# A change to a kernel

A Trainium2 kernel in raw Bass. Each change is traced through the code before it is run; then its result is given, and at the end why.

## The inputs

From the reference program:

~~~python
D_MODEL = 1024
BATCH = 1
SEQ = 512
DEPTH = 1
N_META = 16
GLA_H = 4
GLA_DK = D_MODEL // 2 // GLA_H
GLA_DV = D_MODEL // GLA_H
GLA_LR = 16
GLA_TAU = 16.0
GLA_CHUNK = 64
DSA_H = 16
DSA_DH = D_MODEL // DSA_H
DSA_Q_LORA = D_MODEL // 4
DSA_KV_LAT = D_MODEL // 8
IDX_H = 8
IDX_D = 64
TOPK_MAX = 256
QBLK = 128
ML_H = 4
ML_DK = D_MODEL // 2 // ML_H
ML_DV = D_MODEL // ML_H
ML_CONV = 4
ML_CHUNK = 64
T5_BUCKETS = 32
T5_MAX_DIST = 128
D_FF = 4 * D_MODEL
EPS = 1e-6
NEG = -1e30
COL_SPLITS = (
    GLA_H * GLA_DK, GLA_H * GLA_DK, GLA_H * GLA_DV, GLA_H * GLA_DV, GLA_LR,
    DSA_Q_LORA, DSA_KV_LAT, IDX_D, IDX_H,
    ML_H * ML_DK, ML_H * ML_DK, ML_H * ML_DV, ML_H * ML_DV, ML_H, ML_H,
    D_MODEL, D_MODEL, D_MODEL,
)
N_COLS = sum(COL_SPLITS)
kernel_name = "hybrid_gla_dsa_mlstm_trunk"
~~~

The reference program's inputs, by name, type and shape:

~~~text
x: float32 [1, 512, 1024]
meta_tokens: float32 [16, 1024]
t5_bias: float32 [32, 16]
g_pre_mix: float32 [1, 1024]
w_in: float32 [1, 1024, 9696]
b_in: float32 [1, 9696]
w_gla_a2: float32 [1, 16, 512]
b_gla_a: float32 [1, 512]
g_gla_head: float32 [1, 256]
w_br_gla: float32 [1, 1024, 1024]
g_dsa_q: float32 [1, 256]
w_dsa_uq: float32 [1, 256, 2048]
w_idx_q: float32 [1, 256, 512]
g_dsa_kv: float32 [1, 128]
w_dsa_uv: float32 [1, 16, 128, 64]
idx_ln_g: float32 [1, 64]
idx_ln_b: float32 [1, 64]
w_br_dsa: float32 [1, 1024, 1024]
ml_conv: float32 [1, 4, 1024]
ml_f_bias: float32 [1, 4]
g_ml_head: float32 [1, 256]
w_br_ml: float32 [1, 1024, 1024]
w_out: float32 [1, 1024, 1024]
g_post_mix: float32 [1, 1024]
g_pre_mlp: float32 [1, 1024]
w_up: float32 [1, 1024, 4096]
w_down: float32 [1, 4096, 1024]
g_post_mlp: float32 [1, 1024]
~~~

## The kernel

This version passes the check below. Parts that the changes do not touch are left out, as marked.

~~~python
import concourse.bass as bass
from concourse import mybir
from contextlib import ExitStack
FP32 = mybir.dt.float32
F32R = mybir.dt.float32r
BF16 = mybir.dt.bfloat16
U32 = mybir.dt.uint32
ACT = mybir.ActivationFunctionType
ALU = mybir.AluOpType
D = 1024
SEQ = 512
META = 16
ALL = META + SEQ
HALF = ALL // 2
P = 128
KT = D // P
QT = SEQ // P
HEADS = 4
DK = D // 2 // HEADS
DV = D // HEADS
DSA_H = 16
IDX_H = 8
TOPK = 128
FF = 4 * D
FT = FF // P
BUCKETS = 32
LINE = 655
LPITCH = 656
EPS = 1e-6
BIG = 1e30
MARK = -3e38
TILE_AT = [0, 112, 240, 368, 496]
TILE_ROWS = [112, 128, 128, 128, META]
TILE_KEYS = [128, 256, 384, 512, ALL]
BIAS_AT = [368, 256, 128, 0]
LEVELS = [64, 32, 16, 8, 4, 2, 1]
FROM = [0, P - META, 2 * P - META, 3 * P - META]
DIAG = [P - META, P, P, P + META]
NRAW = 3
NHL = 4
CH = 1024
PIECE = CH // 4
C_GQ, C_GK, C_GV, C_GR, C_GA = 0, 512, 1024, 2048, 3072
C_CQ, C_CKV, C_IK, C_IW = 3088, 3344, 3472, 3536
C_MQ, C_MK, C_MV, C_MO, C_MI, C_MF = 3544, 4056, 4568, 5592, 6616, 6620
C_GATE = 6624
ROWS = {}
ROW_LIST = []
def _rows():
    at = 0
    for name, n, src in [
        ("gq", 4, "b_in"), ("gk", 4, "b_in"), ("gv", 8, "b_in"), ("gr", 8, "b_in"), ("cq", 2, "b_in"), ("ckv", 1, "b_in"),
        ("ik", 1, "b_in"), ("mq", 4, "b_in"), ("mk", 4, "b_in"), ("mv", 8, "b_in"), ("mo", 8, "b_in"), ("gate", 24, "b_in"),
        ("a2", 4, "b_gla_a"), ("hg", 2, "g_gla_head"),
        ("hm", 2, "g_ml_head"), ("dq", 2, "g_dsa_q"), ("dkv", 1, "g_dsa_kv"), ("ig", 1, "idx_ln_g"),
        ("ib", 1, "idx_ln_b"), ("fb", 1, "ml_f_bias"), ("cv", 32, "ml_conv"),
    ]:
        ROWS[name] = at
        ROW_LIST.append((name, n, src))
        at += n
    return at
NROW = _rows()
COLUMNS = {"gq": C_GQ, "gk": C_GK, "gr": C_GR, "cq": C_CQ, "ckv": C_CKV, "mq": C_MQ, "mk": C_MK,
           "mo": C_MO, "gate": C_GATE}
WIDTHS = {"ig": 64, "ib": 64}
JOINED = {"gq": 24, "cq": 3, "mq": 24}
FOLLOWS = ("gk", "gv", "gr", "ckv", "mk", "mv", "mo")
def row_sources(a, name, count, src):
    if name == "ik":
        return [((0, at), a[src][0:1, c0:c0 + n]) for at, c0, n in JOINT]
    if name == "fb":
        return [((0, 64), a[src][0:1, 0:HEADS])]
    w = WIDTHS.get(name, P)
    if src == "ml_conv":
        return [((0, 0), a[src][0].rearrange("k (t p) -> (k t) p", p=P))]
    if name in FOLLOWS:
        return []
    c0 = COLUMNS.get(name, 0)
    count = JOINED.get(name, count)
    part = a[src][0, c0:c0 + count * w].rearrange("(t p) -> t p", p=w)
    if w == 64:
        return [((0, 0), part), ((0, 64), part)]
    return [((0, 0), part)]
NROWDMA = 20
JOINT = [(0, C_IK, 64), (64, C_MI, HEADS), (64 + HEADS, C_IW, 32 - HEADS), (96, C_MF, HEADS), (96 + HEADS, C_GA, 32 - HEADS)]
SCORE_FILL = {1: ["uq4"], 3: ["uq5"], 5: ["uq6"], 7: ["uq7"], 9: ["uq8", "mo0"], 11: ["uq9"], 13: ["uq10"], 15: ["uq11"],
              17: ["uq12", "mo1"], 19: ["uq13"], 21: ["uq14"], 23: ["uq15", "mo2"]}
TAIL_FILL = ["mo3"]
GROUP_FILL = ["gb2", "gb3", "gb4", "gb5", "gb6", "gb7", "mo4", "mo5", "mo6"]
LAST_FILL = "mo7"
RANKED_EARLY = 11
class Tile:
    def __init__(self, kind, m=P, kt=KT, both=False, rhs="x", off=0, width=P):
        self.kind, self.m, self.kt, self.both, self.rhs, self.off, self.width = kind, m, kt, both, rhs, off, width
def plan():
    chunks, tiles = [], {}
    state = {"done": 0, "slot": 0, "freed": [0, 0]}
    def tile(name, use, new=0, kind="F", **k):
        t = Tile(kind, **k)
        t.chunks = list(use)
        t.slot = state["slot"]
        state["slot"] ^= 1
        t.need = state["freed"][t.slot]
        state["freed"][t.slot] += 1
        t.freed = state["freed"][t.slot]
        state["done"] += 1
        t.val = state["done"]
        tiles[name] = t
        for c in t.chunks[:new]:
            chunks[c]["end"] = t.val
        return t
    def chunk(src, c0, ncol, kt=KT, k0=0):
        chunks.append(dict(src=src, c0=c0, n=ncol, kt=kt, k0=k0, end=None))
        return len(chunks) - 1
    def feature(name, src, c0, m=P, kt=KT, both=False, rhs="x"):
        c = chunk(src, c0, m, kt)
        tile(name, [c], 1, kind="F", m=m, kt=kt, both=both, rhs=rhs, off=0, width=m)
    def turned(name, v):
        tile(f"{name}T{v}", [], 0, kind="T")
    feature("cq0", "w_in", C_CQ)
    state["slot"] = 0
    feature("cq1", "w_in", C_CQ + P)
    tiles["cq1"].need = 0
    feature("ik", "w_in", None, both=True)
    feature("ckv", "w_in", C_CKV, both=True)
    for m in range(2):
        feature(f"gb{m}", "w_in", C_GATE + D + m * P)
    c = chunk("w_idx_q", 0, 512, 2)
    for m in range(4):
        tile(f"iq{m}", [c], int(m == 3), kind="F", m=P, kt=2, both=False, rhs="cq", off=m * P, width=512)
    latents = {}
    def query(h):
        if h // 4 not in latents:
            latents[h // 4] = chunk("w_dsa_uq", h // 4 * 512, 512, 2)
        tile(f"uq{h}", [latents[h // 4]], int(h % 4 == 3), kind="F", m=P, kt=2, both=False, rhs="cq", off=h % 4 * P, width=512)
    def gate(name):
        m = int(name[2:])
        feature(name, "w_in", (C_MO if name[:2] == "mo" else C_GATE + D) + m * P)
    for v in SCORE_FILL:
        for name in SCORE_FILL[v]:
            query(int(name[2:])) if name[:2] == "uq" else gate(name)
    for name in TAIL_FILL:
        gate(name)
    for h in range(4):
        query(h)
    for name in GROUP_FILL:
        gate(name)
    gate(LAST_FILL)
    for m in range(8):
        feature(f"yb{m}", "w_br_dsa", m * P, rhs="y")
    def gla(h):
        feature(f"gq{h}", "w_in", C_GQ + h * DK)
        if h == 1:
            turned("gv0", 0)
        feature(f"gk{h}", "w_in", C_GK + h * DK, both=True)
        if h == 1:
            turned("gv0", 1)
        tile(f"gg{h}", [], 0, kind="G")
    def pairs(name, c0, h):
        for v in range(2):
            feature(f"{name}{2 * h + v}", "w_in", c0 + (2 * h + v) * P)
    def gates(name, c0, m0, m1):
        for m in range(m0, m1):
            feature(f"{name}{m}", "w_in", c0 + m * P)
    def value(name, c0, h, v):
        feature(f"{name}{h}{v}", "w_in", c0 + (2 * h + v) * P, both=True)
    gla(0)
    value("gv", C_GV, 0, 0)
    value("gv", C_GV, 0, 1)
    for h in range(HEADS):
        if h + 1 < HEADS:
            gla(h + 1)
        else:
            gates("ta", C_GATE, 0, 2)
        pairs("gr", C_GR, h)
        if h + 1 < HEADS:
            value("gv", C_GV, h + 1, 0)
            value("gv", C_GV, h + 1, 1)
            turned(f"gv{h + 1}", 0)
            turned(f"gv{h + 1}", 1)
    gates("ta", C_GATE, 2, 8)
    for m in range(8):
        feature(f"ya{m}", "w_br_gla", m * P, rhs="y")
    feature("mq0", "w_in", C_MQ, both=True)
    feature("mk0", "w_in", C_MK, both=True)
    value("mv", C_MV, 0, 0)
    value("mv", C_MV, 0, 1)
    for h in range(HEADS):
        more = h + 1 < HEADS
        if more:
            feature(f"mq{h + 1}", "w_in", C_MQ + (h + 1) * DK, both=True)
        else:
            gates("tc", C_GATE + 2 * D, 0, 1)
        if h == 0:
            turned("mv0", 0)
        turned(f"mv{h}", 1)
        if more:
            feature(f"mk{h + 1}", "w_in", C_MK + (h + 1) * DK, both=True)
            value("mv", C_MV, h + 1, 0)
            turned(f"mv{h + 1}", 0)
            value("mv", C_MV, h + 1, 1)
        else:
            gates("tc", C_GATE + 2 * D, 1, 2)
    gates("tc", C_GATE + 2 * D, 2, 8)
    for m in range(8):
        feature(f"yc{m}", "w_br_ml", m * P, rhs="y")
    for hf in range(2):
        for n in range(4):
            c = chunk("w_out", hf * 512, 512, 2, 2 * n)
            tile(f"out{hf}_{n}", [c], 1, kind="O")
            state["slot"] ^= 1
            state["freed"][tiles[f"out{hf}_{n}"].slot] -= 1
    state["slot"] = 0
    for m in range(FT):
        feature(f"up{m}", "w_up", m * P, rhs="n")
    for hf in range(2):
        for n in range(FT // 2):
            c = chunk("w_down", hf * 512, 512, 2, 2 * n)
            tile(f"down{hf}_{n}", [c], 1, kind="O")
            state["slot"] ^= 1
            state["freed"][tiles[f"down{hf}_{n}"].slot] -= 1
    real, held = [], [None] * NHL
    for n, c in enumerate(chunks):
        if c is None:
            continue
        c["r"] = len(real)
        c["raw"] = c["r"] % NRAW
        c["hl"] = n % NHL
        c["after"] = held[c["hl"]]
        held[c["hl"]] = c["end"]
        real.append(c)
    total = [0] * NRAW
    for c in real:
        total[c["raw"]] += 16 * (len(JOINT) if c["c0"] is None else 1)
        c["load"] = total[c["raw"]]
    return chunks, real, tiles
def build(nc, a, line, scratch, rows, out):
    chunks, real, tl = plan()
    ctx = ExitStack()
    with ctx:
        def sb(name, shape, dt=FP32):
            return ctx.enter_context(nc.sbuf_tensor(name, shape, dt))
        def sem(name):
            return ctx.enter_context(nc.semaphore(name))
        def region(offset, specs):
            with ExitStack() as r:
                if offset:
                    r.enter_context(nc.sbuf_tensor(f"below_{specs[0][0]}", [P, offset // 4], FP32))
                return [r.enter_context(nc.sbuf_tensor(n, sh, dt)) for n, sh, dt in specs]
        wraw = sb("wraw", [P, NRAW, CH])
        whi = sb("whi", [P, NHL, CH], F32R)
        wlo = sb("wlo", [P, NHL, CH], F32R)
        ident = sb("ident", [P, P])
        identb = sb("identb", [P, P], BF16)
# ... lines 255 to 264 left out
        XO = 0
        MIXO = XO + 2 * KT * ALL * 4
        YO = MIXO + KT * SEQ * 4
        LO = YO + DSA_H * SEQ * 4
        PTO = LO + 4 * ALL * 4
        KVO = PTO + (2 * QT + 1) * 2 * P * 4
# ... lines 271 to 279 left out
        hold = nc.dram_tensor("hold", (KT, P, SEQ), FP32).ap()
        (table4,) = region(YO, [("table4", [P, 2, ALL], FP32)])
        QO = KVO + (ALL + QT * P + P) * 4 + QT * ALL * 2 + 3 * 72 * 4 + 2 * P * 4
        SO = QO + DSA_H * SEQ * 4
# ... lines 284 to 298 left out
        AO = YO + 2 * KT * SEQ * 4
# ... lines 300 to 304 left out
        BO = AO + (2 * SEQ * 2 + 2 * ALL + 2 * SEQ + 2 * ALL + 2 * QT * DV + 2 * DV + QT * SEQ + SEQ + 2 * SEQ + SEQ + 2 * SEQ + 2 * P) * 4
# ... lines 306 to 323 left out
        GR = slice(64, 64 + HEADS)
        um = um_[GR, :]
        u, lf, bcum, M, fbias = small[GR, :], lf_[GR, :], bcum_[GR, :], M_[GR, :], fbias_[GR, :]
        NO = XO + 2 * KT * SEQ * 4
        nh, nl = region(NO, [("nh", [P, KT, SEQ], F32R), ("nl", [P, KT, SEQ], F32R)])
        UO = NO + 2 * KT * SEQ * 4
# ... lines 330 to 335 left out
        def gate_store(m):
            return [vh[:, 0, 0:2, :].rearrange("p a b -> p (a b)"), vh[:, 0, 2:4, :].rearrange("p a b -> p (a b)"),
                    kh[:, 0, 0:SEQ], qh[:, 0, :], vT[:, 0, 0:SEQ], vT[:, 1, 0:SEQ], AT[:, 0, :], AT[:, 1, :]][m]
        def Ls(v):
            return L[:, v % 6, :] if v % 6 < 4 else rl[:, v % 6 - 4, :]
        GP = [ctx.enter_context(nc.psum_tensor(f"GP{i}", [P, 1024], FP32)) for i in range(2)]
        PA = [ctx.enter_context(nc.psum_tensor(f"PA{i}", [P, 1024], FP32)) for i in range(2)]
        def bank(i):
            return PA[i // 2][:, (i % 2) * SEQ:(i % 2 + 1) * SEQ]
        def halves(ps, n=P):
            return ps[0:n, :].rearrange("p (a b) -> p a b", a=2)[:, :, 0:HALF]
        def two(t, n=P):
            return t[0:n, 0:ALL].rearrange("p (a b) -> p a b", a=2)
        def accumulators(name, hf, t):
            pair = GP if hf else PA
            return pair[t // 2][:, (t % 2) * SEQ:(t % 2 + 1) * SEQ]
        def cc(name, k=0, n=P):
            return col[0:n, ROWS[name] + k:ROWS[name] + k + 1]
# ... lines 354 to 394 left out
        ROUNDS = TOPK // 8 + 1
        SCORES = (QT - 1) * IDX_H
        WIO = 768
        IWR = slice(64, 96)
        WTO = 704
        GROUPS = QT * NHEADS2 + 1
        TAIL = GROUPS - 1
        def pt_d_after(g):
            return max(g + 1 - 2 * NHEADS2, 0)
        NORM_A = 2 * NHEADS2
        def pt_a_after(g):
            return g + 1 + (g == TAIL)
        def pairs_of(t, g):
            return t.rearrange("p (s n) -> p s n", s=2)[:, :, 0:TILE_ROWS[g // NHEADS2]]
# ... lines 409 to 505 left out
        def _(act):
            n = [0]
            def seq(ins):
                n[0] += 1
                ins.then_inc(act_c, 1)
                act.wait_ge(act_c, n[0])
            def lnexp():
                nc.scalar.preload_act_table_set("natural_log_exp_and_others")
            def inv_root(t, src, width, wait=False, add=True):
                seq(nc.scalar.activation(t, src, ACT.Ln, bias=eps[0:t.shape[0], :] if add else 0.0, scale=1.0 / width))
                return nc.scalar.activation(t, t, ACT.Exp, scale=-0.5)
            def ready(name):
                t = tl[name]
                act.wait_ge(gemm_done, t.val)
                return GP[t.slot]
            def whole(name):
                act.wait_ge(gfree[tl[name].slot], tl[name].freed)
# ... lines 523 to 528 left out
            def input_norm(t):
                src = X[:, t, :] if t < QT else Xm[:, :]
                n_ = src.shape[0]
                act.wait_ge(ld_x[t], 16)
                seq(nc.scalar.activation(junk[0:n_, :], src, ACT.Square, accum_out=ss[0:n_, t:t + 1]))
                inv_root(ss[0:n_, t:t + 1], ss[0:n_, t:t + 1], D, wait=True).then_inc(rs_ok, 1)
            def input_high(t):
                if t == QT:
                    act.wait_ge(xt_ps, KT + 1)
                    nc.scalar.activation(xh[:, :, 0:META], PA[1][:, 0:KT * META].rearrange("p (k m) -> p k m", m=META),
                                         ACT.Copy).then_inc(xh_ok, 1)
                    return
                for hf in range(2):
                    act.wait_ge(xt_ps, 2 * t + hf + 1)
                    nc.scalar.activation(xh[:, 4 * hf:4 * hf + 4, META + t * P:META + (t + 1) * P],
                                         bank(2 * (t % 2) + hf).rearrange("p (f n) -> p f n", n=P), ACT.Copy).then_inc(xh_ok, 1)
# ... lines 545 to 553 left out
            def gate_b(m):
                nc.scalar.activation(mix[:, m, :], ready(f"gb{m}")[:, 0:SEQ], ACT.Identity, bias=cc("gate", 8 + m)).then_inc(gfree[tl[f"gb{m}"].slot], 1)
# ... lines 556 to 580 left out
            def index_query(m):
                nc.scalar.activation(qi[:, m, :], ready(f"iq{m}")[:, 0:SEQ], ACT.Copy, scale=0.125).then_inc(gfree[tl[f"iq{m}"].slot], 1)
# ... lines 583 to 589 left out
            def hold_in(m):
                if m:
                    act.wait_ge(hold_out, 16 * m)
                nc.scalar.activation(stage[:, :], ready(f"mo{m}")[:, 0:SEQ], ACT.Identity, bias=cc("mo", m)).then_inc(gfree[tl[f"mo{m}"].slot], 1)
            def hold_away(m):
                whole(f"mo{m}")
                act.dma_start(hold[m], stage[:, :]).then_inc(hold_out, 16)
            def query(h):
                nc.scalar.activation(qlat[:, h, :], ready(f"uq{h}")[:, 0:SEQ], ACT.Copy, scale=-float(P) ** -0.5).then_inc(gfree[tl[f"uq{h}"].slot], 1)
# ... lines 599 to 625 left out
            def exps(v):
                i = v // DSA_H
                r, w = TILE_ROWS[i] if i < QT else P, TILE_KEYS[i]
                act.wait_ge(lg_mn, v + 1)
                nc.scalar.activation(Ls(v)[0:r, 0:w], Ls(v)[0:r, 0:w], ACT.Exp, bias=low[0:r, v:v + 1], scale=-1.0,
                                     accum_out=psm[0:r, v:v + 1]).then_inc(p_exp, 1)
            def normalised(g):
                i = g // NHEADS2
                r, w = TILE_ROWS[i], TILE_KEYS[i]
                act.wait_ge(rc_ok, g + 1)
                for v in (2 * g, 2 * g + 1):
                    nc.scalar.activation(Ls(v)[0:r, 0:w], Ls(v)[0:r, 0:w], ACT.Copy, scale=prec[0:r, v:v + 1]).then_inc(p_nrm_a, 1)
# ... lines 638 to 690 left out
            def gate_of(h):
                ps = ready(f"gg{h}")
                if h:
                    act.wait_ge(gg_l, h)
                    act.wait_ge(G_ok, h)
                nc.scalar.activation(two(gch), halves(ps), ACT.Abs, bias=cc("a2", h)).then_inc(gg_a, 1)
                act.wait_ge(gg_a, h + 1)
                seq(nc.scalar.activation(gch[:, :], gch[:, :], ACT.Exp, scale=-1.0))
                nc.scalar.activation(gch[:, :], gch[:, :], ACT.Ln, bias=1.0).then_inc(gg_l, 1)
            def level(h, l):
                k = len(LEVELS) * h + l
                act.wait_ge(lv_w, k + 1)
                n_ = SEQ // 2 if LEVELS[l] == 1 else SEQ
                nc.scalar.activation(E[:, 0:n_], E[:, 0:n_], ACT.Exp, scale=1.0 / 16.0).then_inc(lv_e, 1)
# ... lines 705 to 715 left out
            def off_out(h):
                act.wait_ge(od_ps, 3 * h + 1)
                nc.scalar.activation(keysT, bank(0).rearrange("p (t n) -> p t n", t=QT), ACT.Copy).then_inc(od_ev, 1)
            def head_square(k, src):
                nc.scalar.activation(sqo[:, :, :], src, ACT.Square).then_inc(av_sq, 1)
            def head_norm(k):
                act.wait_ge(av_ss, k + 1)
                inv_root(rso[:, :], bank(2), DV).then_inc(av_rs, 1)
            def raw(h, v):
                m = 2 * h + v
                ps = ready(f"gr{m}")
                if h:
                    act.wait_ge(silu_ok, 2 * h)
                nc.scalar.activation(gtmp[:, v, :], ps[:, 0:SEQ], ACT.Identity, bias=cc("gr", m)).then_inc(gfree[tl[f"gr{m}"].slot], 1)
            def sigmoids(h):
                for v in range(2):
                    whole(f"gr{2 * h + v}")
                    if h:
                        act.wait_ge(y_ok, 2 * h)
                    nc.scalar.activation(sgate[:, v, :], gtmp[:, v, :], ACT.Sigmoid).then_inc(sg_ok, 1)
                lnexp()
            def gate_in(name, at, m):
                ps = ready(f"{name}{m}")
                nc.scalar.activation(gate_store(m), ps[:, 0:SEQ], ACT.Identity, bias=cc("gate", at + m)).then_inc(gfree[tl[f"{name}{m}"].slot], 1)
            def gates(name):
                for m in range(KT):
                    whole(f"{name}{m}")
                    nc.scalar.activation(gate_store(m), gate_store(m), ACT.Sigmoid).then_inc(gate_ok, 1)
                lnexp()
            def high_parts(base, h):
                for v in range(2):
                    m = 2 * h + v
                    act.wait_ge(y_ok, base + m + 1)
                    nc.scalar.activation(yh[:, m, :], on[:, v, :], ACT.Copy).then_inc(ms_ok, 1)
            def squared(h):
                act.wait_ge(av_ps, h + 1)
                head_square(h, PA[0][:, :].rearrange("p (a b) -> p a b", a=2))
            def value_in(name, h, v):
                if h:
                    act.wait_ge(gemm_done, tl[f"{name}{h - 1}T{v}"].val)
                t = tl[f"{name}{h}{v}"]
                nc.scalar.activation(two(vT[:, v, :]), halves(ready(f"{name}{h}{v}")), ACT.Identity,
                                     bias=cc(name, 2 * h + v)).then_inc(gfree[t.slot], 1)
            def values_copied(h):
                ps = ready(f"gv{h}T1")
                nc.scalar.activation(vh[:, h % 2, :, P:DV], ps[:, 0:SEQ].rearrange("p (t n) -> p t n", t=QT), ACT.Copy)
                nc.scalar.activation(vm[0:META, h % 2, P:DV], ps[0:META, SEQ:SEQ + P], ACT.Copy).then_inc(gfree[tl[f"gv{h}T1"].slot], 1)
# ... lines 763 to 765 left out
            for h in range(HEADS):
                last = h == HEADS - 1
                level(h, 0)
                if h:
# ... lines 770 to 772 left out
                if h:
                    head_norm(h - 1)
                if last:
                    gate_in("ta", 0, 0)
                level(h, 2)
                if h == 0:
                    values_copied(0)
                if last:
                    gate_in("ta", 0, 1)
                else:
# ... lines 783 to 791 left out
                off(h)
                if last:
                    gate_in("ta", 0, 2)
                off_out(h)
                if not last:
                    value_in("gv", h + 1, 0)
                sigmoids(h)
                if not last:
                    value_in("gv", h + 1, 1)
                if last:
                    gate_in("ta", 0, 3)
                    gate_in("ta", 0, 4)
# ... lines 804 to 820 left out
            def conv_in(h, q):
                k = 2 * h + q
                ps = ready(f"m{'qk'[q]}{h}")
                act.wait_ge(zpad, 1)
                if k:
                    act.wait_ge(cv_ok, k)
                nc.scalar.activation(zc[:, 3:3 + ALL].rearrange("p (a b) -> p a b", a=2), halves(ps), ACT.Identity,
                                     bias=cc(f"m{'qk'[q]}", h)).then_inc(gfree[tl[f"m{'qk'[q]}{h}"].slot], 1)
            def conv_sig(h, q):
                k = 2 * h + q
                act.wait_ge(cv_ok, k + 1)
                if k:
                    act.wait_ge(qk_ok, k)
                nc.scalar.activation(sgc[:, :], cv[:, :], ACT.Sigmoid).then_inc(cs_ok, 1)
            def fetch_maxima(h):
                if h:
                    act.wait_ge(md_ok, h)
                    act.wait_ge(w_ok, 8 * h)
                act.wait_ge(rows_out, 32)
                act.dma_start(Mb[:, :], rows[0, h:h + 1, META:ALL].broadcast_to([P, SEQ])).then_inc(mb_ok, 16)
            def maxima(h):
                if h:
                    act.wait_ge(dn_ok, h)
                act.dma_start(emn[:, :], rows[1, h:h + 1, META:ALL].broadcast_to([P, SEQ])).then_inc(em_in, 16)
                act.wait_ge(mb_ok, 16 * (h + 1))
                act.wait_ge(uT_ok, 2)
                if h:
                    act.wait_ge(at_ok, 5 * h)
                act.wait_ge(md_ok, h + 1)
                nc.scalar.activation(Wt[:, :], Mt[:, :], ACT.Exp, bias=uTt[:, h:h + 1], scale=-1.0).then_inc(w_ok, 1)
            def floor_of(h):
                act.wait_ge(em_in, 16 * (h + 1))
                nc.scalar.activation(emn[:, :], emn[:, :], ACT.Exp).then_inc(em_ok, 1)
            def decay(h, j):
                if j >= 2:
                    act.wait_ge(at_ok, 5 * h + j - 1)
                at, d = FROM[j], DIAG[j]
                nc.scalar.activation(Wd[:, j % 2, 0:d], Md[:, at:at + d], ACT.Exp, bias=uT[:, j, h:h + 1], scale=-1.0).then_inc(w_ok, 1)
                if j < QT - 1:
                    nc.scalar.activation(Wd[:, j % 2, d:SEQ - at], Mb[:, at + d:SEQ], ACT.Exp, bias=uT[:, j, h:h + 1],
                                         scale=-1.0).then_inc(w_ok, 1)
            def fetch_gates(h):
                act.wait_ge(y_ok, 8 + 2 * h)
                act.wait_ge(hold_out, 16 * KT)
                act.dma_start(sgate[:, :, :], hold[2 * h:2 * h + 2].rearrange("v p n -> p v n")).then_inc(ld_mo, 16)
            def out_gate(h, v):
                act.wait_ge(ld_mo, 16 * (h + 1))
                nc.scalar.activation(sgate[:, v, :], sgate[:, v, :], ACT.Sigmoid).then_inc(mo_sig, 1)
# ... lines 869 to 875 left out
            def head_squares(h):
                act.wait_ge(av_ps, HEADS + h + 1)
                nc.scalar.activation(sqo[:, :, :], PA[0][:, :].rearrange("p (a b) -> p a b", a=2), ACT.Square).then_inc(av_sq, 1)
                act.wait_ge(dn_ok, h + 1)
                nc.scalar.activation(gtmp[:, 1, :], gtmp[:, 0, :], ACT.Square, scale=(2 * EPS) ** 0.5).then_inc(dn_sq, 1)
            def head_root(h):
                act.wait_ge(av_ss, HEADS + h + 1)
                inv_root(rso[:, :], bank(2), DV, add=False).then_inc(av_rs, 1)
# ... lines 884 to 932 left out
            def first_half(k, t, src):
                seq(nc.scalar.activation(jk[:, :], src, ACT.Square, accum_out=ssf[:, k, t, 0:1]))
                return nc.scalar.activation(ssf[:, k, t, 0:1], ssf[:, k, t, 0:1], ACT.Identity, bias=eps[:, :], scale=1.0 / D)
            def root(k, t, src):
                seq(nc.scalar.activation(jk[:, :], src, ACT.Square, accum_out=ssf[:, k, t, 1:2]))
                seq(nc.scalar.activation(ssf[:, k, t, 0:1], ssf[:, k, t, 1:2], ACT.Ln, bias=ssf[:, k, t, 0:1], scale=1.0 / D))
                return nc.scalar.activation(ssf[:, k, t, 0:1], ssf[:, k, t, 0:1], ACT.Exp, scale=-0.5)
# ... lines 940 to 942 left out
            def projected(t):
                act.wait_ge(tok_done, t + 1)
                act.wait_ge(h0_ss, t + 1)
                root(0, t, accumulators("out", 1, t)).then_inc(o_ss, 1)
            def high_norm(t):
                for hf in range(2):
                    act.wait_ge(nt_ps, 2 * t + hf + 1)
                    nc.scalar.activation(nh[:, 4 * hf:4 * hf + 4, t * P:(t + 1) * P],
                                         accumulators("out", hf, t).rearrange("p (f n) -> p f n", n=P), ACT.Copy).then_inc(nh_ok, 1)
            def residual(t):
                act.wait_ge(h_ok, 2 * t + 1)
                seq(first_half(1, t, hres[:, t, 0:SEQ]))
                if t == QT - 1:
                    high_norm(t)
                act.wait_ge(h_ok, 2 * t + 2)
                seq(root(1, t, hres[:, t, SEQ:D]))
                nc.scalar.activation(dg[:, t, :], ident[:, :], ACT.Copy, scale=ssf[:, 1, t, 0:1]).then_inc(dg_ok, 1)
# ... lines 960 to 970 left out
            def hidden_high(k):
                act.wait_ge(U_ok, k % FT + 1)
                if k >= 4:
                    act.wait_ge(gemm_done, tl[f"down{(k - 4) // FT}_{(k - 4) % FT // 2}"].val)
                nc.scalar.activation(uh[:, k % 4, :], U[:, k % FT, :], ACT.Copy).then_inc(uh_ok, 1)
# ... lines 976 to 992 left out
        def _(dve):
            n = [0]
            def seq(ins):
                n[0] += 1
                ins.then_inc(dve_c, 1)
                dve.wait_ge(dve_c, n[0])
            def ready(name):
                t = tl[name]
                dve.wait_ge(gemm_done, t.val)
                return GP[t.slot]
            def whole(name):
                dve.wait_ge(gfree[tl[name].slot], tl[name].freed)
            def twice(out_, meta, signal):
                nc.vector.tensor_copy(out_.rearrange("p (a b) -> p a b", a=2),
                                      meta.unsqueeze(1).broadcast_to([meta.shape[0], 2, META])).then_inc(signal, 1)
# ... lines 1008 to 1110 left out
            def ranked_after(g):
                return min(RANKED_EARLY + 2 * g + max(g - 8, 0) // 2, len(rest))
# ... lines 1113 to 1126 left out
            def inverted(g):
                r = TILE_ROWS[g // NHEADS2]
                dve.wait_ge(p_exp, 2 * g + 2)
                nc.vector.reciprocal(prec[0:r, 2 * g:2 * g + 2], psm[0:r, 2 * g:2 * g + 2]).then_inc(rc_ok, 1)
            def normalised(g):
                i = g // NHEADS2
                r, w = TILE_ROWS[i] if i < QT else P, TILE_KEYS[i]
                dve.wait_ge(p_exp, 2 * g + 2)
                seq(nc.vector.reciprocal(prec[0:r, 2 * g:2 * g + 2], psm[0:r, 2 * g:2 * g + 2]))
                for v in (2 * g, 2 * g + 1):
                    ts(Ls(v)[0:r, 0:w], Ls(v)[0:r, 0:w], prec[0:r, v:v + 1], None, ALU.mult).then_inc(p_nrm, 1)
# ... lines 1138 to 1173 left out
            def values(name, h, v):
                ps, c = ready(f"{name}{h}T{v}"), slice(v * P, (v + 1) * P)
                nc.vector.tensor_copy(vh[:, h % 2, :, c], ps[:, 0:SEQ].rearrange("p (t n) -> p t n", t=QT))
                nc.vector.tensor_copy(vm[0:META, h % 2, c], ps[0:META, SEQ:SEQ + P]).then_inc(gfree[tl[f"{name}{h}T{v}"].slot], 1)
            def q_in(h):
                ts(qg[:, h % 2, :, 0:P], ready(f"gq{h}")[:, 0:SEQ].rearrange("p (t n) -> p t n", t=QT), cc("gq", h), DK ** -0.5, ALU.add, ALU.mult).then_inc(gfree[tl[f"gq{h}"].slot], 1)
            def k_in(h):
                ts(two(kh[:, h % 2, :]), halves(ready(f"gk{h}")), cc("gk", h), None, ALU.add).then_inc(gfree[tl[f"gk{h}"].slot], 1)
            def forget(h):
                ps = ready(f"gg{h}")
                g0 = G[:, h % 2, :]
                dve.wait_ge(gg_l, h + 1)
                ts(two(g0), halves(ps), cc("a2", h), 0.0, ALU.add, ALU.min).then_inc(gfree[tl[f"gg{h}"].slot], 1)
            def forget_sums(h):
                g0 = G[:, h % 2, :]
                whole(f"gg{h}")
                seq(tt(gch[:, :], g0, gch[:, :], ALU.subtract))
                nc.vector.tensor_tensor_scan(g0[:, 0:META], ones[:, 0:META], gch[:, 0:META], 0.0, ALU.mult, ALU.add)
                for i in range(QT):
                    s0 = slice(META + i * P, META + (i + 1) * P)
                    ins = nc.vector.tensor_tensor_scan(g0[:, s0], ones[:, :], gch[:, s0], 0.0, ALU.mult, ALU.add)
                ins.then_inc(G_ok, 1)
            def parts(t, B):
                v = t.rearrange("p (n two b) -> p n two b", two=2, b=B)
                return v[:, :, 0, :], v[:, :, 1, :]
            def lv_write(h, l):
                B = LEVELS[l]
                lo_, up = parts(G[:, h % 2, META:ALL], B)
                N = SEQ // (2 * B)
# ... lines 1203 to 1212 left out
            def lv_mul(h, l):
                B = LEVELS[l]
# ... lines 1215 to 1230 left out
            def lv_select(h, l):
# ... lines 1232 to 1237 left out
                if l < len(LEVELS) - 1:
                    B = LEVELS[l]
# ... lines 1240 to 1275 left out
            def sum_squares(k):
                dve.wait_ge(av_sq, k + 1)
                tt(sqo[:, 0, :], sqo[:, 0, :], sqo[:, 1, :], ALU.add).then_inc(sum_sq, 1)
            def scaled(k, gname, src):
                dve.wait_ge(av_rs, k + 1)
                for v in range(2):
                    stt(on[:, v, :], src(v), cc(gname, v), rso[:, :], ALU.mult, ALU.mult).then_inc(on_ok, 1)
            def silus(h):
                for v in range(2):
                    m = 2 * h + v
                    dve.wait_ge(sg_ok, m + 1)
                    tt(sgate[:, v, :], gtmp[:, v, :], sgate[:, v, :], ALU.mult).then_inc(silu_ok, 1)
            def branch_out(base, h):
                dve.wait_ge(on_ok, base + 2 * h + 2)
                for v in range(2):
                    if base:
                        dve.wait_ge(mo_sig, 2 * h + v + 1)
                    else:
                        dve.wait_ge(silu_ok, 2 * h + v + 1)
                    tt(on[:, v, :], on[:, v, :], sgate[:, v, :], ALU.mult).then_inc(y_ok, 1)
            def low_parts(base, h):
                for v in range(2):
                    m = 2 * h + v
                    dve.wait_ge(ms_ok, base + m + 1)
                    tt(yl[:, m, :], on[:, v, :], yh[:, m, :].bitcast(FP32), ALU.subtract).then_inc(yl_b, 1)
            def finish(h):
                if h:
                    dve.wait_ge(ms_ok, 2 * h)
                    dve.wait_ge(yl_b, KT + 2 * h)
                scaled(h, "hg", lambda v: bank(v))
                branch_out(0, h)
# ... lines 1307 to 1422 left out
            def masked(h):
                dve.wait_ge(mb_ok, 16 * (h + 1))
                tt(Md[:, :], Mb[:, :], later[:, :], ALU.add)
                tt(Mt[:, :], Mb[0:2 * META, SEQ - META:SEQ], later_t[:, :], ALU.add).then_inc(md_ok, 1)
            def weights_of(h, j):
                dve.wait_ge(s_ps, 4 * h + j + 1)
                if h and j == 0:
                    dve.wait_ge(av_ps, HEADS + h)
                b, w = bank((2 + j) % 4), SEQ - FROM[j]
                dve.wait_ge(w_ok, 8 * h + min(2 * j + 3, 8))
                tt(AT[:, j, 0:w], b[:, 0:w], Wd[:, j % 2, 0:w], ALU.mult).then_inc(at_ok, 1)
                if j == QT - 1:
                    tt(ATt[0:2 * META, :], b[0:2 * META, SEQ - META:SEQ], Wt[:, :], ALU.mult).then_inc(at_ok, 1)
            def weight_sums(h):
                dve.wait_ge(at_ok, 5 * h + 5)
                t = Wd[:, 0, :]
                seq(tt(t[:, FROM[1]:SEQ], AT[:, 0, FROM[1]:SEQ], AT[:, 1, 0:SEQ - FROM[1]], ALU.add))
                for j in (2, 3):
                    seq(tt(t[:, FROM[j]:SEQ], t[:, FROM[j]:SEQ], AT[:, j, 0:SEQ - FROM[j]], ALU.add))
                t = t[0:META, SEQ - META:SEQ]
                tt(t, t, ATt[0:META, :], ALU.add).then_inc(sum_w, 1)
            def denominator(h):
                dve.wait_ge(av_ps, HEADS + h + 1)
                dve.wait_ge(em_ok, h + 1)
                seq(tt(gtmp[:, 0, :], bank(3), emn[:, :], ALU.max))
                stt(gtmp[:, 0, :], bank(3), -1.0, gtmp[:, 0, :], ALU.mult, ALU.max).then_inc(dn_ok, 1)
            def head_sums(h):
                dve.wait_ge(av_sq, HEADS + h + 1)
                seq(tt(sqo[:, 0, :], sqo[:, 0, :], sqo[:, 1, :], ALU.add))
                dve.wait_ge(dn_sq, h + 1)
                seq(stt(sqo[:, 0, :], gtmp[:, 1, :], BIG, sqo[:, 0, :], ALU.min, ALU.add))
                seq(nc.vector.tensor_copy(sqr[:, 1, :], sqo[:, 0, :]))
                tt(sqr[:, 0, :], sqo[:, 0, :], sqr[:, 1, :].bitcast(FP32), ALU.subtract).then_inc(sum_sq, 1)
            def head_scaled(h):
                if h:
                    dve.wait_ge(ms_ok, 8 + 2 * h)
                    dve.wait_ge(yl_b, 2 * KT + 2 * h)
                scaled(HEADS + h, "hm", bank)
# ... lines 1461 to 1496 left out
            def add_to_residual(name, t, k, signal):
                for hf in range(2):
                    c = slice(hf * SEQ, (hf + 1) * SEQ)
                    seq(stt(xn[:, t, c], accumulators(name, hf, t), ssf[:, k, t, 0:1], gains[:, 0, c], ALU.mult, ALU.mult))
                    tt(hres[:, t, c], hres[:, t, c], xn[:, t, c], ALU.add).then_inc(signal, 1)
            def first_gained(t):
                dve.wait_ge(h0_ss, t + 1)
                tt(accumulators("out", 0, t), accumulators("out", 0, t), gains[:, 0, 0:SEQ], ALU.mult).then_inc(g0_ok, 1)
# ... lines 1505 to 1516 left out
            def low_norm(t):
                for hf in range(2):
                    dve.wait_ge(nh_ok, 2 * t + hf + 1)
                    c = slice(t * P, (t + 1) * P)
                    tt(nl[:, 4 * hf:4 * hf + 4, c], accumulators("out", hf, t).rearrange("p (f n) -> p f n", n=P),
                       nh[:, 4 * hf:4 * hf + 4, c].bitcast(FP32), ALU.subtract).then_inc(nl_ok, 1)
# ... lines 1523 to 1536 left out
            def hidden_low(k):
                dve.wait_ge(U_ok, k % FT + 1)
                dve.wait_ge(uh_ok, k + 1)
                tt(ul[:, k % 4, :], U[:, k % FT, :], uh[:, k % 4, :].bitcast(FP32), ALU.subtract).then_inc(ul_ok, 1)
# ... lines 1541 to 1562 left out
        def _(pe):
            mm = nc.tensor.matmul
            def rhs(kind, k):
                if kind == "x":
                    return xh[:, k, META:ALL], xl[:, k, META:ALL]
                h_, l_ = {"cq": (cqh, cql), "y": (yh, yl), "n": (nh, nl)}[kind]
                return h_[:, k, :], l_[:, k, :]
            def gemm(name, part=None):
# ... lines 1571 to 1604 left out
                if part != 0 and ks[-1] == t.kt - 1:
                    ins.then_inc(gemm_done, 1)
            def token_gemm(name, n, hf, parts, tiles=range(QT), last=False):
                c = chunks[tl[f"{name}{hf}_{n}"].chunks[0]]
                pe.wait_ge(split_done, c["r"] + 1)
                stop = n == (4 if name == "out" else FT // 2) - 1
                for k in range(2):
                    ah, al = parts(k)
                    for i in tiles:
                        for p_, (av, wt) in enumerate([(ah, whi), (ah, wlo), (al, whi)]):
                            ins = mm(accumulators(name, hf, i), av[:, i * P:(i + 1) * P], wt[:, c["hl"], k * SEQ:(k + 1) * SEQ],
                                     start=(n == 0 and k == 0 and p_ == 0), stop=(stop and k == 1 and p_ == 2))
                if last:
                    ins.then_inc(gemm_done, 1)
                return ins
            def transposed_in(t):
                pe.wait_ge(xn_ok, t + 1)
                if t >= 2:
                    pe.wait_ge(xl_ok, 2 * (t - 1))
                for hf in range(2):
                    for f in range(4):
                        ins = nc.tensor.transpose(bank(2 * (t % 2) + hf)[:, f * P:(f + 1) * P],
                                                  X[:, t, (4 * hf + f) * P:(4 * hf + f + 1) * P], ident[:, :])
                    ins.then_inc(xt_ps, 1)
            def warm(n, at):
                for _ in range(n):
                    mm(at, ones[:, :], ones[:, :], start=True, stop=True)
# ... lines 1632 to 1643 left out
            ins.then_inc(line_ps, 1)
            def half(name, hf, pairs, first, last):
                t = tl[name]
                s0 = chunks[t.chunks[0]]["hl"]
                at = int(name[2]) * SEQ + hf * 2 * P
                c = slice(at, at + 2 * P)
                tok = slice(META + hf * 2 * P, META + (hf + 1) * 2 * P)
                for k in range(KT):
                    for p_, (wt, xx) in enumerate(pairs):
                        ins = mm(GP[t.slot][:, c], wt[:, s0, k * P:(k + 1) * P], xx[:, k, tok],
                                 start=(first and k == 0 and p_ == 0), stop=(last and k == KT - 1 and p_ == len(pairs) - 1))
                return ins
            high, low = [(whi, xh), (whi, xl)], [(wlo, xh)]
# ... lines 1657 to 1672 left out
            def summed(ps, src):
                for b in range(2):
                    ins = mm(ps[:, b * SEQ:b * SEQ + HALF], ones[:, :], src[:, b * HALF:(b + 1) * HALF], start=True, stop=True)
                ins.then_inc(ssq_ps, 1)
            def evacuated(*names):
                for nm in names:
                    pe.wait_ge(gfree[tl[nm].slot], tl[nm].freed)
# ... lines 1680 to 1841 left out
            pe.wait_ge(yl_b, KT)
            gemm("yb0", 1)
            for m in range(1, KT):
                gemm(f"yb{m}")
            def level(h, l):
                k = 8 * h + l
                pe.wait_ge(lv_qk, 7 * h + l + 1)
                if l == len(LEVELS) - 1:
                    pe.wait_ge(lv_sel, k - 2)
                elif k >= 4:
                    pe.wait_ge(lv_sel, k - 3)
                if h and l == 0:
                    pe.wait_ge(on_ok, 2 * h)
                    pe.wait_ge(av_rs, h)
                for i in range(QT):
                    if l < len(LEVELS) - 1:
                        b = (7 * h + l) % 2
                        n_ = P - LEVELS[l]
                        ins = mm(bank(k % 4)[0:n_, i * 64:(i + 1) * 64], KL[:, b, i * P:i * P + n_], QL[:, b, i * 64:(i + 1) * 64],
                                 start=True, stop=True)
                    else:
                        w = P + P // 2
                        ins = mm(bank(2 + i // 2)[:, i % 2 * w:(i % 2 + 1) * w], kh[:, h % 2, META + i * P:META + (i + 1) * P],
                                 qg[:, h % 2, i, :], start=True, stop=True)
                ins.then_inc(lv_ps, 1 + (l == len(LEVELS) - 1))
            def weighted(h):
                for v in range(2):
                    for j in range(QT):
                        o_ = bank(v)[:, j * P:(j + 1) * P]
                        mm(o_, vh[:, h % 2, j, v * P:(v + 1) * P], AT[:, j, 0:P], start=True, stop=False)
                        ins = mm(o_, states[:, j, v * P:(v + 1) * P], QQ[:, j * P:(j + 1) * P], start=False, stop=True)
                return ins
            def squares(k):
                pe.wait_ge(sum_sq, k + 1)
                if k < HEADS:
                    mm(bank(2), ones[:, :], sqo[:, 0, :], start=True, stop=True).then_inc(av_ss, 1)
                else:
                    mm(bank(2), onesr[:, :], sqr[:, 1, :], start=True, stop=False)
                    mm(bank(2), onesr[:, :], sqr[:, 0, :], start=False, stop=True).then_inc(av_ss, 1)
            gemm("gq0")
            gemm("gk0")
            pe.wait_ge(ld_a, 32)
            pe.wait_ge(gla_c, 2)
            for nm in ("gg0", "gv00", "gv01"):
                gemm(nm)
            for h in range(HEADS):
                def nxt(kind, part=None):
                    if h + 1 < HEADS:
                        gemm(f"{kind[0:2]}{h + 1}{kind[2:]}", part)
                    elif kind != "gg":
                        gemm({"gq": "ta0", "gk": "ta1", "gv0": "ta2", "gv1": "ta3", "gvT0": "ta4"}[kind], part)
                evacuated(f"gq{h}", f"gk{h}")
                nxt("gq")
                if h:
                    squares(h - 1)
                else:
                    gemm("gv0T0")
                nxt("gk")
                if h == 0:
                    gemm("gv0T1")
                level(h, 0)
                nxt("gg")
                level(h, 1)
                gemm(f"gr{2 * h}", 0)
                level(h, 2)
                gemm(f"gr{2 * h}", 1)
                level(h, 3)
                gemm(f"gr{2 * h + 1}", 0)
                level(h, 4)
                gemm(f"gr{2 * h + 1}", 1)
                level(h, 5)
                nxt("gv0", 0)
                level(h, 6)
                nxt("gv0", 1)
                pe.wait_ge(lv_sel, 8 * h + 8)
                pe.wait_ge(od_q, 6 * h + 1)
                pe.wait_ge(km_ok, h + 1)
                nc.tensor.transpose(bank(0)[:, 0:P], km[:, h % 2, :], ident[:, :])
                for j in range(QT - 1):
                    ins = nc.tensor.transpose(bank(0)[:, (j + 1) * P:(j + 2) * P], KHt[:, META + j * P:META + (j + 1) * P], ident[:, :])
                ins.then_inc(od_ps, 1)
                nxt("gv1", 0)
                pe.wait_ge(od_ev, h + 1)
                evacuated(f"gv{h}T0", f"gv{h}T1")
                mm(bank(1)[:, 0:DV], keysT[:, 0, :], vm[:, h % 2, :], start=True, stop=True)
                for j in range(QT - 1):
                    o_ = bank(1 + (j + 1) // 2)[:, (j + 1) % 2 * DV:((j + 1) % 2 + 1) * DV]
                    ins = mm(o_, keysT[:, j + 1, :], vh[:, h % 2, j, :], start=True, stop=True)
                    if j % 2 == 0:
                        ins.then_inc(od_ps, 1)
                nxt("gv1", 1)
                nxt("gvT0")
                pe.wait_ge(od_q, 6 * h + 6)
                weighted(h).then_inc(av_ps, 1)
                if h + 1 < HEADS:
                    gemm(f"gv{h + 1}T1")
            gemm("ta5")
            squares(HEADS - 1)
            gemm("ta6")
            gemm("ta7")
            pe.wait_ge(yl_b, 2 * KT)
            for m in range(KT - 2):
                gemm(f"ya{m}")
            pe.wait_ge(u_ok, 1)
            idg = ident[GR, GR]
            for t in range(QT):
                nc.tensor.transpose(bank(0)[:, t * HEADS:(t + 1) * HEADS], u[:, t * P:(t + 1) * P], idg)
            nc.tensor.transpose(bank(0)[0:2 * META, QT * HEADS:(QT + 1) * HEADS], um, idg).then_inc(uT_ps, 1)
            for m in range(KT - 2, KT):
                gemm(f"ya{m}")
            gemm("mq0")
            gemm("mk0")
            for nm in ("mv00", "mv01"):
                gemm(nm)
            pe.wait_ge(M_ok, 1)
            pe.wait_ge(uT_ok, 2)
            def scores(h, j):
                if h and j == 1:
                    pe.wait_ge(dn_ok, h)
                if h and j == 2:
                    pe.wait_ge(on_ok, 2 * (HEADS + h))
                b = bank((2 + j) % 4)
                ins = mm(b[:, 0:SEQ - FROM[j]], kh[:, h % 2, j * P:(j + 1) * P], qh[:, h % 2, FROM[j]:SEQ], start=True, stop=True)
                if j == QT - 1:
                    ins = mm(b[:, SEQ - META:SEQ], km[:, h % 2, :], qh[:, h % 2, SEQ - META:SEQ], start=True, stop=True)
                ins.then_inc(s_ps, 1)
            def recalled(b, lhs, few):
                for j in range(QT):
                    mm(b[:, FROM[j]:SEQ], lhs(j), AT[:, j, 0:SEQ - FROM[j]], start=(j == 0), stop=False)
                return mm(b[:, SEQ - META:SEQ], few, ATt[:, :], start=False, stop=True)
            for h in range(HEADS):
                def nxt(kind, part=None):
                    if h + 1 < HEADS:
                        gemm(f"{kind[0:2]}{h + 1}{kind[2:]}", part)
                    else:
                        gemm({"mq": "tc0", "mk": "tc1", "mv0": "tc2", "mvT0": "tc3", "mv1": "tc4"}[kind], part)
                pe.wait_ge(qk_ok, 2 * h + 2)
                pe.wait_ge(km_ok, HEADS + h + 1)
                if h == 0:
                    pe.wait_ge(ml_c, 2)
                nxt("mq", 0)
                if h:
                    squares(HEADS + h - 1)
                nxt("mq", 1)
                if h:
                    pe.wait_ge(av_rs, HEADS + h)
                else:
                    gemm("mv0T0")
                scores(h, 0)
                scores(h, 1)
                gemm(f"mv{h}T1")
                nxt("mk")
                scores(h, 2)
                scores(h, 3)
                nxt("mv0")
                pe.wait_ge(at_ok, 5 * h + 5)
                evacuated(f"mv{h}T0", f"mv{h}T1")
                for v in range(2):
                    c = slice(v * P, (v + 1) * P)
                    recalled(bank(v), lambda j: vh[:, h % 2, j, c], vm[:, h % 2, c])
                mm(bank(3)[:, 0:FROM[1]], ones[:, :], AT[:, 0, 0:FROM[1]], start=True, stop=True)
                pe.wait_ge(sum_w, h + 1)
                mm(bank(3)[:, FROM[1]:SEQ], ones[:, :], Wd[:, 0, FROM[1]:SEQ], start=True, stop=True).then_inc(av_ps, 1)
                nxt("mvT0")
                nxt("mv1")
            squares(2 * HEADS - 1)
            for m in range(5, KT):
                gemm(f"tc{m}")
            pe.wait_ge(yl_b, 3 * KT)
            for m in range(KT):
                gemm(f"yc{m}")
            def mixed(n_):
                return lambda k: (mixh[:, 2 * n_ + k, :], mixl[:, 2 * n_ + k, :])
            pe.wait_ge(on_ok, 4 * HEADS)
            for n_ in range(4):
                pe.wait_ge(yl_b, 3 * KT + 2 * n_ + 2)
                token_gemm("out", n_, 0, mixed(n_), last=True)
            evacuated("yc6", "yc7")
            def transposed(t, which=range(2)):
                for hf in which:
                    pe.wait_ge(n_ok, 2 * t + hf + 1)
                    for f in range(4):
                        ins = nc.tensor.transpose(accumulators("out", hf, t)[:, f * P:(f + 1) * P],
                                                  xn[:, t, (4 * hf + f) * P:(4 * hf + f + 1) * P], ident[:, :])
                        if t == QT - 2 and hf == 0 and f == 0:
                            ins.then_inc(gemm_done, 1)
                    ins.then_inc(nt_ps, 1)
            def half(name, hf):
                t = tl[name]
                s0 = chunks[t.chunks[0]]["hl"]
                pe.wait_ge(gfree[t.slot], t.need)
                pe.wait_ge(split_done, chunks[t.chunks[0]]["r"] + 1)
                tok = slice(hf * 2 * P, (hf + 1) * 2 * P)
                for k in range(KT):
                    if hf and k == KT // 2:
                        pe.wait_ge(nl_ok, 8)
                    for p_, (wt, xx) in enumerate([(whi, nh), (whi, nl), (wlo, nh)]):
                        ins = mm(GP[t.slot][:, tok], wt[:, s0, k * P:(k + 1) * P], xx[:, k, tok],
                                 start=(hf == 0 and k == 0 and p_ == 0), stop=(hf == 1 and k == KT - 1 and p_ == 2))
                return ins
            for t in range(QT):
                for n_ in range(4):
                    ins = token_gemm("out", n_, 1, mixed(n_), tiles=[t])
                    if t == QT - 1 and n_ < 3:
                        ins.then_inc(gemm_done, 1)
                    if t >= 2 and n_ == 1:
                        transposed(t - 2)
                ins.then_inc(tok_done, 1)
            pe.wait_ge(tok_done, QT)
            transposed(2)
            pe.wait_ge(nl_ok, 4)
            half("up0", 0)
            transposed(3, [0])
            pe.wait_ge(nl_ok, 6)
            half("up1", 0)
            transposed(3, [1])
            pe.wait_ge(nl_ok, 7)
            half("up0", 1).then_inc(gemm_done, 1)
            pe.wait_ge(dg_ok, QT)
            for t in range(QT):
                ins = mm(accumulators("out", 0, 0)[:, t * P:(t + 1) * P], ones[:, :], dg[:, t, :], start=True, stop=True)
            ins.then_inc(rr_ps, 1)
            half("up1", 1).then_inc(gemm_done, 1)
            for m in range(2, FT):
                gemm(f"up{m}")
            def hidden(n_):
                return lambda k: (uh[:, (2 * n_ + k) % 4, :], ul[:, (2 * n_ + k) % 4, :])
            for n_ in range(FT // 2):
                pe.wait_ge(ul_ok, 2 * n_ + 2)
                token_gemm("down", n_, 0, hidden(n_), last=True)
            evacuated(f"up{FT - 1}", f"up{FT - 2}")
            for n_ in range(FT // 2 - 2):
                pe.wait_ge(ul_ok, FT + 2 * n_ + 2)
                token_gemm("down", n_, 1, hidden(n_), last=True)
            for t, n_ in [(0, 0), (1, 0), (0, 1), (1, 1), (2, 0), (2, 1), (3, 0), (3, 1)]:
                pe.wait_ge(ul_ok, 2 * FT - 2 + 2 * n_)
                ins = token_gemm("down", FT // 2 - 2 + n_, 1, hidden(FT // 2 - 2 + n_), tiles=[t])
                if n_:
                    ins.then_inc(tok_done, 1)
_INS = ["x", "meta_tokens", "t5_bias", "g_pre_mix", "w_in", "b_in", "w_gla_a2", "b_gla_a", "g_gla_head", "w_br_gla",
        "g_dsa_q", "w_dsa_uq", "w_idx_q", "g_dsa_kv", "w_dsa_uv", "idx_ln_g", "idx_ln_b", "w_br_dsa", "ml_conv",
        "ml_f_bias", "g_ml_head", "w_br_ml", "w_out", "g_post_mix", "g_pre_mlp", "w_up", "w_down", "g_post_mlp"]
def bucket_onehot():
    import numpy as np
    import math
    n = np.maximum(LINE - 1 - (P - 1) - np.arange(LINE), 0)
    nf = np.maximum(n, 1).astype(np.float32)
    half = BUCKETS // 2
    large = half + (np.log(nf / np.float32(half)) / np.float32(math.log(128 / half)) * np.float32(half)).astype(np.int32)
    b = np.where(n < half, n, np.minimum(large, BUCKETS - 1))
    return (np.arange(BUCKETS)[:, None] == b[None, :]).astype(np.float32)
def kernel(**inputs):
    import numpy as _np
    import concourse.bacc as _bacc
    from concourse.bass_utils import run_bass_kernel_spmd as _run
    nc = _bacc.Bacc("TRN2", target_bir_lowering=False, num_devices=1)
    arrays, aps = {}, {}
    for name in _INS:
        v = _np.ascontiguousarray(inputs[name])
        arrays[f"in_{name}"] = v
        aps[name] = nc.dram_tensor(f"in_{name}", v.shape, FP32, kind="ExternalInput").ap()
    v = bucket_onehot()
    arrays["in_onehot"] = v
    aps["onehot"] = nc.dram_tensor("in_onehot", v.shape, FP32, kind="ExternalInput").ap()
    line = nc.dram_tensor("bias_line", (DSA_H, LINE), FP32).ap()
    scratch = nc.dram_tensor("line_rows", (P, DSA_H, LPITCH), FP32).ap()
    rows = nc.dram_tensor("gate_rows", (2, HEADS, ALL), FP32).ap()
    out = nc.dram_tensor("out_h", (1, SEQ, D), FP32, kind="ExternalOutput").ap()
    build(nc, aps, line, scratch, rows, out)
    r = _run(nc, [arrays], core_ids=[0])
    return r.results[0]["out_h"]
~~~

## The check

Each version is built for the chip and then run in the instruction-level simulator with its race detector on. The run must end, and the outputs must be finite and agree with the reference within bounds. A version can fail by a data race, a semaphore race, a deadlock, NaN or inf, wrong values, a read of memory that it has not written, or a refusal by the build. The simulator fills memory that was never written with NaN and refuses most reads of bytes that still belong to an earlier tile. The race detector takes semaphore waits and drains, with what follows from them, as order. Queue order serves between TensorE's matmuls and transposes, except in the row-tile case below; on another engine it does not order a compute instruction's write after an earlier compute instruction's read, whatever the distance. It also counts as data races, when nothing orders them, two engines on one PSUM bank and 32-partition quadrant, reads included; two matmuls from different row tiles of one tiling mode into one bank and quadrant; and two Pool instructions in which different Q7 cores both read or both write the same 16 partitions, the cores being counted from each operand's start partition. A wait on an engine's compute instruction covers its earlier compute instructions. Most reads of SBUF or PSUM bytes last written under another tensor's name are refused, padding included.

## Change 1, to the kernel above

~~~diff
--- before.py
+++ after.py
@@ -37,7 +37,7 @@
 FROM = [0, P - META, 2 * P - META, 3 * P - META]
 DIAG = [P - META, P, P, P + META]
 NRAW = 3
-NHL = 4
+NHL = 3
 CH = 1024
 PIECE = CH // 4
 C_GQ, C_GK, C_GV, C_GR, C_GA = 0, 512, 1024, 2048, 3072
@@ -2039,8 +2039,9 @@
                         ins = mm(GP[t.slot][:, tok], wt[:, s0, k * P:(k + 1) * P], xx[:, k, tok],
                                  start=(hf == 0 and k == 0 and p_ == 0), stop=(hf == 1 and k == KT - 1 and p_ == 2))
                 return ins
+            token_gemm("out", 0, 1, mixed(0), last=True)
             for t in range(QT):
-                for n_ in range(4):
+                for n_ in range(1, 4):
                     ins = token_gemm("out", n_, 1, mixed(n_), tiles=[t])
                     if t == QT - 1 and n_ < 3:
                         ins.then_inc(gemm_done, 1)
~~~

### Trace

1. Hunk one: `NHL = 4` becomes 3. It resizes `whi` and `wlo` (`[P, NHL, CH]`) and changes `c["hl"] = n % NHL` and `c["after"]`, the `gemm_done` value that releases a slot. Hunk two adds `token_gemm("out", 0, 1, mixed(0), last=True)` and makes the tile loop run `range(1, 4)`. It touches the GP banks, `split_done` and `gemm_done`.

2. Size: each of `whi` and `wlo` shrinks by 1024*4 = 4096 bytes a partition, 8 KiB in all. The printed region offsets (XO, YO, NO and so on) do not contain NHL. Growth is negative, so no space fault comes from here. The new operands are the same tensors and names as before.

3. Is any set of four chunks live at once? The old out pass kept all four out1 chunks live: tile 0 used n=0..3, and tile 3 used them again. With three slots that set would not fit. Let out1_0 have slot s. Then out1_1 has s+1, out1_2 has s+2, and out1_3 has s again with `after = out1_0.end`. The hoisted call reads out1_0 for tiles 0..3, and `last=True` increments `gemm_done` on its final matmul. No later line reads out1_0. The remaining loop holds n=1,2,3 in three distinct slots.

4. Can the split of out1_3 be stuck? It needs `gemm_done` at out1_0.val. The hoisted call waits only for `split_done` of out1_0, before any wait for out1_3. By the printed waits there is no cycle.

5. Count of increments. Let V be the value of out0_3. Before, t=3 gave V+1, V+2, V+3 for n=0,1,2, and `transposed(2)` gave V+4 at hf=0, f=0. Now the hoisted call gives V+1; t=3, n=1 and n=2 give V+2 and V+3; `transposed(2)` still gives V+4. The plan's values are met in order, and none is early for the slot it frees. V+4 follows the last n=3 matmul, and TensorE matmuls complete in program order per the Trainium skill's TensorE page. Later `up0` still gets V+5.

6. Accumulation. `start` is true only at n=0, k=0, p_=0. `accumulators("out", 1, t)` is GP[t//2], half t%2: four separate 2 KiB banks. The hoisted call starts each bank once. Does a later start clear another group's bits? The Trainium skill's PSUM page limits the clear to the bank written, so each partial sum survives until n=1..3. `stop` remains at n=3. At t=2, n=1, `transposed(0)` writes PA and GP banks of tile 0 only, whose sum is complete and consumed under `n_ok`. At t=3, `transposed(1)` uses tile 1's banks. Tiles 2 and 3 are untouched.

7. Early writes to all four GP banks: are they still being read? `evacuated("yc6", "yc7")` stands before the hoisted call and covers both GP slots. `mixed(0)` was already waited for through `yl_b` in the hf=0 pass. ACT reads a GP bank in `projected(t)` only after `tok_done` t+1, which follows that tile's n=3; meanwhile PE writes later tiles' banks.

8. The next chunks: up0 takes out1_1's slot (V+2), up1 takes out1_2's (V+3), up2 takes out1_3's (V+4). PE reaches V+2 and V+3 at t=3 and V+4 in `transposed(2)`, all before `half("up0", 0)` and before it asks for up2. The halves keep up0 and up1 live together: two slots of three.

9. Other multi-chunk spans. The latent chunk for uq8..uq11 is followed by mo0, the uq12 latent, then mo1. mo1 takes the first latent's slot after uq11, and mo1 runs after uq12, so that holds. mo3 takes the uq12 latent's slot after uq15, earlier in PE order. The closing down list needs chunks 14 and 15 together: two slots. The early `half` indexes `int(name[2])`, fitting cq0 and cq1 only: two slots.

10. The gr and gv gemms are cut into parts 0 and 1, but only `level` calls or transposes lie between the parts, so no extra chunk is live. `token_gemm` for hf=0 uses one chunk at a time.

11. The splitter's own stream, and any literal slot index or wait on an out1 value in it, are left out, as is part of `gemm`. Lookahead drops from three spare chunks to two; whether other work on the splitting engine depends on that cannot be read from these lines.

12. Weighing: no printed line yields a fault. The riskiest access is the overwrite of out1_0's slot by out1_3, closed by `last=True` on the hoisted call, with the count restored by `range(1, 4)`. The remaining risk is a cycle in the unseen splitter order. The forecast is a pass.

Verdict before the run: it passes the check (chance of passing: 80 in 100).

### Result

The version passed the check. It also gave the right result on a Trainium2 chip.

## Why change 1 passed

A near version deadlocked:

~~~text
DeadlockException: Deadlock detected!
simulate(): machine quiescent with 45 timeline(s) still parked — deadlock:
  core 0 I-10972: parked on SemWait { wait: SyncWait { sync_type: semaphore, id: 104, ant_name: Some("split_done"), wait_mode: sem_ge_imm, wait_value: Some(113), wait_reg: None }, receive_overhead_ns: 29 }
  core 0 I-1
~~~

From that version to this one:

~~~diff
--- before.py
+++ after.py
@@ -2040,6 +2040,7 @@
                                  start=(hf == 0 and k == 0 and p_ == 0), stop=(hf == 1 and k == KT - 1 and p_ == 2))
                 return ins
+            token_gemm("out", 0, 1, mixed(0), last=True)
             for t in range(QT):
-                for n_ in range(4):
+                for n_ in range(1, 4):
                     ins = token_gemm("out", n_, 1, mixed(n_), tiles=[t])
                     if t == QT - 1 and n_ < 3:
~~~

With `NHL = 3`, `c["hl"] = n % NHL` puts out1_0 (`r` = 109) and out1_3 (`r` = 112) in one slot of `whi` and `wlo`. `c["after"]` makes the split of out1_3 depend on out1_0's `gemm_done` value, V+1, where V is out0_3's value. The near version keeps `for n_ in range(4)` inside the tile loop, so tile 0 already waits for out1_3. Its `pe.wait_ge(split_done, c["r"] + 1)` is a wait for 113, the value in the message. V+1 would come only at `t == QT - 1`, behind that wait on the same in-order engine. The parked instruction is likely this PE wait, since the message names no engine.

In the passing version `token_gemm("out", 0, 1, mixed(0), last=True)` does out1_0 for all four tiles and signals V+1 before any wait for 113. The loop over `range(1, 4)` then needs three chunks, which three slots hold. The loop's t=3 signals give V+2 and V+3, and `transposed(2)` gives V+4, so the planned values stand.

Opening four accumulation groups early is safe. `accumulators("out", 1, t)` gives each tile its own 2 KiB bank, and the Trainium skill's PSUM page limits a `start` clear to the bank written. The slot rule comes from the code, and the cycle from the code and the message; the splitter's own wait on `c["after"]` is in the lines left out.

The trace in hindsight. The forecast was right. Steps 3 to 5 decided it: the slot shared by out1_0 and out1_3, the early V+1 and the unchanged count. Step 10 is false in "only `level` calls or transposes lie between the parts": matmuls into `bank(1)` and `bank(2)` lie between the `gv1` parts. It also leaves out the `mq` gemms, which are cut in two as well, with `squares(HEADS + h - 1)` between their parts. None of these takes a weight chunk, so its conclusion stands. Step 11 rested on the left-out splitter. The pass settles that doubt for this build: its order makes no cycle with three slots.

To carry over. When a ring of weight slots shrinks, count the chunks that each loop nest keeps live before its first release, and check that the release of the oldest is signalled ahead of the wait for the chunk that reuses its slot.
